# A change to a kernel

A Trainium2 kernel in Tile. Each change is traced through the code before it is run; then its result is given, and at the end why.

## The inputs

From the reference program:

~~~python
D_MODEL = 1024
BATCH = 1
SEQ = 512
DEPTH = 4
N_MIXERS = 4
N_A = (DEPTH + 3) // 4
N_B = (DEPTH + 2) // 4
N_C = (DEPTH + 1) // 4
N_D = DEPTH // 4
HEAD_DIM = 64
NORM_EPS = 1e-5
FFN_HIDDEN = ((8 * D_MODEL + 3 * 256 - 1) // (3 * 256)) * 256
RW_HEADS = D_MODEL // HEAD_DIM
RW_N = HEAD_DIM
RW_DECAY_LORA = 64
RW_AAA_LORA = 64
RW_GATE_LORA = 128
RW_GN_EPS = 64e-5
SW_Q_HEADS = 16
SW_KV_HEADS = 2
SW_GROUP = SW_Q_HEADS // SW_KV_HEADS
SW_WINDOW = 128
SW_BLOCK = 128
ROPE_THETA = 10000.0
SG_CHUNK = 128
SG_WIDTH = 2 * D_MODEL
SG_GROUPS = 16
SG_GROUP_DIM = SG_WIDTH // SG_GROUPS
GLA_HEADS = 4
GLA_DK = D_MODEL // 2
GLA_DV = D_MODEL
GLA_HK = GLA_DK // GLA_HEADS
GLA_HV = GLA_DV // GLA_HEADS
GLA_GATE_LORA = 16
GLA_TAU = 16.0
GLA_CHUNK = 64
kernel_name = 'hybrid_interleaved_rwkv7_swa_sgu_gla'
~~~

The reference program's inputs, by name, type and shape:

~~~text
x: float32 [1, 512, 1024]
positions: int32 [1, 512]
norm_mix: float32 [4, 1024]
norm_ffn: float32 [4, 1024]
ffn_w_in: float32 [4, 1024, 5632]
ffn_w_out: float32 [4, 2816, 1024]
norm_final: float32 [1024]
rw_mu: float32 [1, 6, 1024]
rw_w_rkv: float32 [1, 3, 1024, 1024]
rw_w0: float32 [1, 1024]
rw_w1: float32 [1, 1024, 64]
rw_w2: float32 [1, 64, 1024]
rw_a0: float32 [1, 1024]
rw_a1: float32 [1, 1024, 64]
rw_a2: float32 [1, 64, 1024]
rw_g1: float32 [1, 1024, 128]
rw_g2: float32 [1, 128, 1024]
rw_k_k: float32 [1, 1024]
rw_k_a: float32 [1, 1024]
rw_r_k: float32 [1, 16, 64]
rw_gn_g: float32 [1, 1024]
rw_gn_b: float32 [1, 1024]
rw_w_o: float32 [1, 1024, 1024]
sw_w_qkv: float32 [1, 1024, 1280]
sw_b_qkv: float32 [1, 1280]
sw_sinks: float32 [1, 16]
sw_w_o: float32 [1, 1024, 1024]
sw_b_o: float32 [1, 1024]
sg_w_in: float32 [1, 1024, 4096]
sg_b_in: float32 [1, 4096]
sg_ln_g: float32 [1, 2048]
sg_ln_b: float32 [1, 2048]
sg_w_s: float32 [1, 16, 128, 128]
sg_b_s: float32 [1, 16, 128]
sg_w_o: float32 [1, 2048, 1024]
sg_b_o: float32 [1, 1024]
gla_w_in: float32 [1, 1024, 3088]
gla_w_a2: float32 [1, 16, 512]
gla_b_a: float32 [1, 512]
gla_gn_g: float32 [1, 1024]
gla_w_o: float32 [1, 1024, 1024]
~~~

## The kernel

This version passes the check below. Parts that the changes do not touch are left out, as marked.

~~~python
import bisect
import math
import re
from contextlib import ExitStack
import concourse.bass as bass
import concourse.tile as tile
from concourse import mybir
F32 = mybir.dt.float32
F32R = mybir.dt.float32r
I32 = mybir.dt.int32
AF = mybir.ActivationFunctionType
ALU = mybir.AluOpType
AX = mybir.AxisListType
PSUM = bass.MemoryType.PSUM
P = 128
S = 512
D = 1024
KT = D // P
HID = 2816
# ... lines 20 to 24 left out
WIDTHS = (512, 512, 512, 512, 384, 384)
# ... lines 26 to 32 left out
class View:
    def __init__(self, buf, dims, p0, lo, steps):
        self.buf, self.dims, self.p0, self.lo, self.steps = buf, dims, p0, lo, steps
# ... lines 36 to 42 left out
        return math.prod(n for n, _ in self.dims[1:])
# ... lines 44 to 51 left out
        dims, p0, lo = [], self.p0, self.lo
# ... lines 53 to 62 left out
    def rearrange(self, pattern, **sizes):
        left, right = [[g.strip("()").split() for g in re.findall(r"\([^)]*\)|\S+", x)] for x in pattern.split("->")]
        at = {}
        for g, (n, s) in zip(left, self.dims):
            known = math.prod(sizes.get(w, 1) for w in g)
            for w in reversed(g):
                m = sizes[w] if w in sizes else n // known
                at[w] = (m, s)
                s *= m
        dims = []
        for g in right:
            n, s = at[g[-1]]
            for w in reversed(g[:-1]):
                assert at[w][0] == 1 or at[w][1] == n * s, pattern
                n *= at[w][0]
            dims.append((n, s))
        return self.derive(dims, lambda t: t.rearrange(pattern, **sizes))
    def unsqueeze(self, axis):
        return self.derive(self.dims[:axis] + [(1, 0)] + self.dims[axis:], lambda t: t.unsqueeze(axis))
    def to_broadcast(self, shape):
        return self.derive([(n, s if n == m else 0) for (m, s), n in zip(self.dims, shape)], lambda t: t.to_broadcast(shape))
# ... lines 84 to 130 left out
    def tile(self, shape, dtype, name):
        b = Buf(self, shape, dtype, name)
        self.bufs_made.append(b)
        dims, s = [], 1
        for n in reversed(shape[1:]):
            dims.insert(0, (n, s))
            s *= n
        return View(b, [(shape[0], 0)] + dims, 0, 0, ())
# ... lines 139 to 145 left out
class Program:
# ... lines 147 to 150 left out
        self.tc, self.ops, self.last = tc, [], None
        nc = tc.nc
        self.tensor, self.vector, self.scalar = Engine(self, "PE", nc.tensor), Engine(self, "DVE", nc.vector), Engine(self, "ACT", nc.scalar)
# ... lines 154 to 158 left out
    def add(self, eng, call, cost, lat):
# ... lines 160 to 170 left out
        self.last = op
        return op
    def record(self, eng, what, args, kw):
# ... lines 174 to 190 left out
        for v, w in [(v, False) for v in reads] + [(v, True) for v in writes]:
# ... lines 192 to 196 left out
            p0, p1, lo, hi = v.box()
# ... lines 198 to 212 left out
        columns = sum(v.free() == 1 and v is not views[0] and n > 1 for v in views)
# ... lines 214 to 373 left out
        for _ in range(n):
# ... lines 375 to 391 left out
    def count(self, work, span, t, cost, columns):
# ... lines 393 to 396 left out
        part = min(1.0, ((n + 1) * span - t) / cost)
# ... lines 398 to 407 left out
class K:
    def __init__(self, prog, d, es):
# ... lines 410 to 412 left out
        self.sm = self.pool("sm", 2)
        self.ps = self.pool("ps", 8, space=PSUM)
        nc, c = self.nc, self.const
        self.ident = c.tile([P, P], F32, name="ident")
# ... lines 417 to 435 left out
    def weight_pools(self, raw, part, es=None, **kw):
# ... lines 437 to 459 left out
        for n, (r, _) in vec_rows().items():
# ... lines 461 to 468 left out
    def pair(self):
        return self.slot(F32R), self.slot(F32R)
    def bank(self):
        return self.ps.tile([P, S], F32, name="ps")
    def weights(self, view, nk, n, pool=False):
        nc = self.nc
        raw = self.wr.tile([P, 1024], F32, name="wraw")
        hi = self.wh.tile([P, 1024], F32R, name="whi")
        lo = self.wl.tile([P, 1024], F32R, name="wlo")
# ... lines 478 to 487 left out
    def mm3(self, out, ah, al, bh, bl, start, stop):
        mm = self.nc.tensor.matmul
        mm(out, ah, bh, start=start, stop=False, skip_group_check=True)
        mm(out, ah, bl, start=False, stop=False, skip_group_check=True)
        mm(out, al, bh, start=False, stop=stop, skip_group_check=True)
    def gemm(self, w, x, evac, ncol=P):
        ps = self.bank()
        hi, lo = self.weights(w, KT, ncol)
# ... lines 496 to 506 left out
        runs = [ks[i:i + 2] for i in range(0, len(ks), 2)]
# ... lines 508 to 525 left out
    def finish(self, half, nh):
# ... lines 527 to 529 left out
        for b in bs:
            sq = self.slot()
# ... lines 532 to 560 left out
    def parts(self, ts):
        out = []
        for t in ts:
            n = t.shape[-1]
            hi, lo = self.pair()
# ... lines 566 to 587 left out
        for _ in range(3):
# ... lines 589 to 591 left out
    def rcol(self, b0=0, b1=NB):
        nc = self.nc
        ms, col = [self.sm.tile([P, NB], F32, name=n)[:, :b1 - b0] for n in ("ms", "rcol")]
# ... lines 595 to 599 left out
    def token_squares(self):
        nc = self.nc
        ss, ms = self.sm.tile([P, 2 * NB], F32, name="ss2"), self.sm.tile([P, NB], F32, name="ms")
        st, mv = self.lay.tile([P, 2, 6], F32, name="xst"), self.lay.tile([P, 2], F32, name="xmv")
# ... lines 604 to 619 left out
    def rstd(self, ms=None):
        nc = self.nc
        if ms is None:
            col = self.rcol()
        else:
            col = self.sm.tile([P, NB], F32, name="rcol")
# ... lines 626 to 629 left out
        bc = self.slot()
        if ms is None:
            nc.vector.tensor_copy(bc, ps)
            return col, bc
        nc.scalar.copy(bc, ps)
        return ps, bc
# ... lines 636 to 651 left out
    def ffn(self, i, g_next):
        nc, d = self.nc, self.d
        col = self.rcol()
        neg = self.sm.tile([P, NB], F32, name="ncol")
        nc.vector.tensor_scalar(neg, col, -1.0, None, op0=ALU.mult)
# ... lines 657 to 659 left out
        for n, part in enumerate(PARTS):
            gs = {}
            for kh, j in enumerate(part):
                w = d['ffn_w_a'][i, j] if j < 4 else d['ffn_w_b'][i, j - 4]
                blocks.append((n, kh, gs, self.hidden(w, WIDTHS[j], x, col, neg, gs, kh)))
        for m, (n, kh, gs, steps) in enumerate(blocks):
            for _ in steps:
                pass
            if kh:
                if m + 1 < len(blocks):
                    for _ in range(2):
# ... lines 671 to 674 left out
        at = {v: k for k, v in self.LEFT.items()}
        return self.parts(q[at[key]] if key in at else self.combine(q, key))
    def out_fast(self, *a):
        for _ in self.out_steps(*a):
            pass
    def out_steps(self, w, nsub, x, last):
# ... lines 681 to 683 left out
        for name, ps in self.seven(w, S, x, nsub):
            for half, nh, sign in where[name]:
# ... lines 686 to 688 left out
                if last and name in ('m2', 'm6', 'm7', 'm4'):
                    self.finish(half, nh)
            yield
    def seven(self, w, W, x, nsub=4, rows=False):
        nc = self.nc
        m = 1024 // W
        us = [(k, min(m, nsub - k)) for k in range(0, nsub, m)] if rows else [(k, min(2, nsub - k)) for k in range(0, nsub, 2)]
        def load(q):
            t = []
            for k, n in us:
                raw = self.wr.tile([P, 1024], F32, name="wraw")[:, :n * W]
                nc.sync.dma_start(raw, w[q][:, k * W:(k + n) * W])
                t.append(raw)
            return t
        def add(a, q):
            for (k, n), t in zip(us, a):
                nc.gpsimd.dma_start(t, w[q][:, k * W:(k + n) * W], accum_op=ALU.add)
        def mm(key, ps, raw, first, last):
            xs = x(key)
            for u, (k0, n) in enumerate(us):
                hi = self.wh.tile([P, 1024], F32R, name="whi")[:, :n * W]
                lo = self.wl.tile([P, 1024], F32R, name="wlo")[:, :n * W]
                self.split(raw[u], hi, lo)
                if rows:
                    for j in range(W // P):
                        for k in range(n):
                            xh, xl = xs[(k0 + k) // 2]
                            t = slice((k0 + k) % 2 * 256, (k0 + k) % 2 * 256 + 256)
                            c = slice(k * W + j * P, k * W + (j + 1) * P)
                            self.mm3(ps[:, j * 256:(j + 1) * 256], hi[:, c], lo[:, c], xh[:, t], xl[:, t],
                                     first and k0 + k + j == 0, last and k0 + k == nsub - 1)
                    continue
                for b in range(2):
                    for k in range(n):
                        if callable(xs):
                            (xh, xl), t = xs(k0 + k), slice(b * P, (b + 1) * P)
                        else:
                            (xh, xl), t = xs[u], slice(k * 256 + b * P, k * 256 + (b + 1) * P)
                        c = slice(k * W, (k + 1) * W)
                        self.mm3(ps[b], xh[:, t], xl[:, t], hi[:, c], lo[:, c], first and k0 + k == 0, last and k0 + k == nsub - 1)
        banks = lambda: self.bank() if rows else [self.bank()[:, :W] for _ in range(2)]
        a = load(0)
        p = banks()
        mm('x11', p, a, True, True)
# ... lines 733 to 735 left out
        mm('x12', s, e, True, True)
        yield 'm2', s
        b = load(2)
        add(b, 0)
        r = banks()
        mm('s5', r, b, True, True)
        yield 'm5', r
        c = load(3)
        add(b, 3)
        t = banks()
        mm('s3', t, c, True, True)
        yield 'm3', t
        add(c, 2)
        mm('s6', p, b, False, True)
        yield 'm6', p
        mm('s7', p, c, False, True)
        yield 'm7', p
        add(b, 1)
        mm('x22', p, b, False, True)
        yield 'm4', p
    def hidden(self, w, W, x, col, neg, gs, kh):
        nc = self.nc
        got, gate = {}, {}
        def copy(ps):
            e = [self.slot()[:, :W] for _ in range(2)]
            for b in range(2):
                nc.scalar.copy(e[b], ps[b])
            return e
        def give(up, half):
# ... lines 765 to 767 left out
            for j0 in range(0, W // P, 2):
                ps = self.bank()
                n = min(2, W // P - j0)
                for j in range(n):
                    for b in range(2):
                        nc.tensor.transpose(ps[:, (j * 2 + b) * P:(j * 2 + b + 1) * P], up[b][:, (j0 + j) * P:(j0 + j + 1) * P], self.ident)
                t = self.more()[:, :n * 256]
                nc.scalar.copy(t, ps[:, :n * 256])
                gs.setdefault((kh, half), []).append(t)
        for name, ps in self.seven(w, W, x):
            if name in ('m1', 'm5'):
                got[name] = copy(ps)
            elif name == 'm2':
                gate[0] = got['m1']
                for b in range(2):
                    nc.vector.tensor_add(gate[0][b], ps[b], gate[0][b])
                    nc.scalar.activation(gate[0][b], gate[0][b], AF.Silu, scale=col[:, b:b + 1])
            elif name == 'm3':
                got[name] = [self.slot()[:, :W] for _ in range(2)]
# ... lines 787 to 795 left out
            else:
                gate[1] = [self.slot()[:, :W] for _ in range(2)]
                for b in range(2):
                    nc.scalar.activation(gate[1][b], ps[b], AF.Silu, scale=col[:, b + 2:b + 3])
                give(got['m5'], 1)
            yield
    def out_proj(self, w, x, last=True):
        for nh in range(2):
            c = slice(nh * S, nh * S + S)
            def ev(b, ps):
                self.nc.vector.tensor_add(self.h[b][:, c], ps, self.h[b][:, c])
                if last and b % 2:
                    self.finish(b // 2, nh)
            self.gemm_tok(w, nh * S, x, ev, last and nh == 1 and len(x) >= 4)
    def rope_tables(self):
# ... lines 811 to 820 left out
        for nm, off in (("cos", 0.25), ("sin", 0.0)):
            n = self.slot()
            nc.vector.tensor_scalar(n, ang, 0.15915494309189535, off, op0=ALU.mult, op1=ALU.add)
            nc.vector.tensor_scalar(n, n, magic, None, op0=ALU.add)
            nc.vector.tensor_scalar(n, n, magic, off, op0=ALU.subtract, op1=ALU.subtract)
            r = self.slot()
            nc.vector.scalar_tensor_tensor(r, n, -6.28125, ang, op0=ALU.mult, op1=ALU.add)
            nc.vector.scalar_tensor_tensor(r, n, -0.0019350051879882812, r, op0=ALU.mult, op1=ALU.add)
            nc.vector.scalar_tensor_tensor(r, n, -3.0199159819567e-07, r, op0=ALU.mult, op1=ALU.add)
            nc.vector.tensor_scalar(r, r, 3.1415925, -3.1415925, op0=ALU.min, op1=ALU.max)
            nc.scalar.activation(r, r, AF.Sin)
            res.append(r)
# ... lines 833 to 836 left out
    def rwkv(self, g, g_next, slots):
        nc, d = self.nc, self.d
        ex, inner, early, wide, tall = [ExitStack() for _ in range(5)]
        keepers = self.pool("rk", 16, ex)
        self.rw = self.pool("rw", 1, inner)
        one = lambda name, dt=F32, w=S: self.rw.tile([P, w], dt, name=name)
        vt = [[one(f"v{b}{c}") for c in range(2)] for b in range(NB)]
        twa, tg = one("twa"), one("tg")
        lp = self.pool("lp", 2, inner)
        keep, sel, rs = one("keep"), one("sel", w=30), one("kkrs", w=NB * 16)
# ... lines 847 to 854 left out
        nc.vector.memset(sel, 0.0)
        nc.vector.memset(sel[:64, 14:15], 1.0)
        nc.vector.memset(sel[64:, 15:16], 1.0)
        near, rbc = self.rstd(ms)
        xx = []
        def mixed(c, k):
            t = tp.tile([P, S], F32, name="t")
            x = xp.tile([P, S], F32R, name="slot"), xp.tile([P, S], F32R, name="slot")
            nc.vector.scalar_tensor_tensor(t, xx[k], v['rw_mu'](c * KT + k), hn[k], op0=ALU.mult, op1=ALU.add)
            self.split(t, *x)
            return x
        def lora(c, w, m, out, f):
            hi, lo = self.weights(w, KT, m)
            ps = self.bank()
            for k in range(KT):
                self.mm3(ps[:m], hi[:, k, :], lo[:, k, :], *mixed(c, k), k == 0, k == KT - 1)
            nc.scalar.activation(out, ps[:m], f)
        rf, kf = [[keepers.tile([P, S], F32, name="rk") for _ in range(KT)] for _ in range(2)]
        ps = [self.bank() for _ in range(KT)]
        for k in range(KT):
# ... lines 875 to 877 left out
            nc.vector.tensor_sub(b[:, 1:], hn[k][:, :S - 1], hn[k][:, 1:])
            nc.vector.tensor_scalar(b[:, 0:1], hn[k][:, 0:1], -1.0, None, op0=ALU.mult)
            xx.append(b)
            hi, lo = self.weights(d['rw_w_k'][k * P:(k + 1) * P, :], 1, D)
            x = mixed(2, k)
            for n in range(KT):
                c = slice(n * P, (n + 1) * P)
                self.mm3(ps[n], hi[:, 0, c], lo[:, 0, c], *x, k == 0, k == KT - 1)
        for n in range(KT):
            nc.scalar.copy(kf[n], ps[n])
        heads = self.bank()
        for n in range(KT):
            sq = tp.tile([P, S], F32, name="t")
            nc.scalar.activation(sq, kf[n], AF.Square, scale=v['rw_k_k'](n))
            nc.tensor.matmul(heads[:16], sel[:, 14 - 2 * n:30 - 2 * n], sq, start=n == 0, stop=n == KT - 1)
        x = [mixed(0, k) for k in range(KT)]
        for n in range(KT):
            self.gemm(d['rw_w_r'][n], x, lambda ps: nc.scalar.copy(rf[n], ps))
            if n == 1:
                hs = tp.tile([P, S], F32, name="t")
                nc.scalar.copy(hs[:16], heads[:16])
                ps = self.bank()
                for b in range(NB):
                    nc.tensor.transpose(ps[:, b * 16:(b + 1) * 16], hs[:16, b * P:(b + 1) * P], self.ident[:16, :16])
                hc = self.sm.tile([P, NB * 16], F32, name="kkss")
                nc.vector.tensor_scalar(hc, ps[:, :NB * 16], 1e-24, None, op0=ALU.max)
                self.rsqrt(rs, hc)
            if n == 0:
                lora(1, d['rw_w1'], 64, twa[:64], AF.Tanh)
            if n == 2:
                lora(4, d['rw_a1'], 64, twa[64:], AF.Identity)
            if n == 4:
                lora(5, d['rw_g1'], P, tg, AF.Sigmoid)
        x = [mixed(3, k) for k in range(KT)]
        tall.close()
        cp = self.pool("cp", 1, early)
        mk = cp.tile([P, 7 * 64 + 1], F32, name="mk")
        nc.sync.dma_start(mk, d['rw_masks'])
        m = lambda j: mk[:, j * 64:(j + 1) * 64]
        self.mk = dict(prod=mk[:, :2 * P], low=(m(4), m(5)), b16=m(6), odd=mk[:, 7 * 64:])
# ... lines 918 to 926 stand in the diff
        def ahead(n):
            cs = slice(n * 256, n * 256 + 256)
            wa, g2 = lp.tile([P, 256], F32, name="wa"), lp.tile([P, 256], F32, name="g2")
            nc.sync.dma_start(wa[:64], d['rw_w2'][0][:, cs])
            nc.sync.dma_start(wa[64:], d['rw_a2'][0][:, cs])
            nc.sync.dma_start(g2, d['rw_g2'][0][:, cs])
            half = slice((n % 2) * 256, (n % 2) * 256 + 256)
            sb = dict(n=n, pairs=(2 * n, 2 * n + 1), cs=cs, wa=wa, g2=g2, v=[vt[b][n // 2][:, half] for b in range(NB)])
            subs.append(sb)
            self.rwkv_prepare(sb, rf, kf, twa, keep, sel, rs, ka1)
            for hf in range(2):
                self.rwkv_products(sb, hf)
            self.rwkv_inverse(sb)
            self.rwkv_direct(sb)
        ahead(0)
        for c in range(2):
            self.gemm_tok(d['rw_w_v'], c * S, x, lambda b, ps: nc.scalar.copy(vt[b][c], ps))
        wide.close()
        self.pl.update({m: self.pool(m, c, late, side="right") for m, c in LATE})
        oo = []
        for n in range(4):
            if n < 3 and ORDER:
                ahead(n + 1)
            sb = subs[n]
            sb['oo'] = [(keepers.tile([P, S], F32R, name="rk"), keepers.tile([P, S], F32R, name="rk")) for _ in range(2)]
            oo += sb['oo']
            self.rwkv_chain(sb, tg)
            if n < 3 and not ORDER:
                ahead(n + 1)
        self.load_h()
        self.rwkv_out_proj(oo, 0, 6)
        late.close()
        early.close()
        inner.close()
        self.stream(slots)
        self.begin(g_next)
        self.out_proj(d['rw_w_o'][6 * P:, :], oo[6:])
        ex.close()
    def rwkv_out_proj(self, oo, k0, k1):
        nc = self.nc
        W = 256
        for n in range(D // W):
            c = slice(n * W, (n + 1) * W)
            ps = [self.bank() for _ in range(2)]
            for k in range(k0, k1, 2):
                raw, hi, lo = self.part("et"), self.part("et", F32R), self.part("et", F32R)
                nc.sync.dma_start(raw.rearrange("p (k n) -> p k n", k=2), self.d['rw_w_o'][k * P:(k + 2) * P, c].rearrange("(k p) n -> p k n", p=P))
                nc.scalar.copy(hi, raw)
                nc.vector.tensor_sub(lo, raw, hi)
                for b in range(NB):
                    o, t = ps[b // 2][:, (b % 2) * W:(b % 2 + 1) * W], slice(b * P, (b + 1) * P)
                    for j in range(2):
                        r = slice(j * W, (j + 1) * W)
                        xh, xl = oo[k + j]
                        self.mm3(o, xh[:, t], xl[:, t], hi[:, r], lo[:, r], k + j == k0 and b % 2 == 0, k + j == k1 - 1)
            for b in range(NB):
                nc.vector.tensor_add(self.h[b][:, c], ps[b // 2][:, (b % 2) * W:(b % 2 + 1) * W], self.h[b][:, c])
    def part(self, name, dt=F32, w=S):
        p = self.pl[name]
        return p.tile([P, w], dt, name="slot" if p is self.big else name)
    def rwkv_prepare(self, sb, rf, kf, twa, keep, sel, rs, ka1):
        nc, v = self.nc, self.v
        C, G = 64, 2
        NC = S // C
        DEC = math.exp(-0.5)
        col = lambda j: slice(j * P, (j + 1) * P)
        sb['pend'] = pend = self.sm.tile([P, G, NC], F32, name="pend")
        sb['bonus'] = bonus = self.sm.tile([P, NB, G, 2], F32, name="bonus")
        sb['qk'], sb['kb'], sb['kn'] = [], [], []
        rs3 = rs.rearrange("p (b j) -> p b j", b=NB)
        ew = []
        for i, p in enumerate(sb['pairs']):
            sw, a = self.part("ew"), self.part("ew")
            ew.append((sw, a))
            for t, q, nm in ((sw, slice(0, 64), 'rw_w0'), (a, slice(64, P), 'rw_a0')):
                ps = self.bank()
                nc.tensor.matmul(ps, sb['wa'][q, col(i)], twa[q], start=True, stop=True)
                nc.scalar.activation(t, ps, AF.Sigmoid, bias=v[nm](p))
        for i, p in enumerate(sb['pairs']):
            sw, a = ew[i]
            qk, kb = [self.hp.tile([P, 2 * S], F32, name="h") if sb['n'] % 2 == 0 else self.part("qk", w=2 * S) for _ in range(2)]
            sb['qk'].append(qk)
            sb['kb'].append(kb)
# ... lines 1010 to 1012 left out
            e, ei, kk, wide, kn = [self.part("et") for _ in range(5)]
            nc.vector.tensor_tensor_scan(sw, keep, sw, 0.0, op0=ALU.mult, op1=ALU.add)
            nc.scalar.activation(e, sw, AF.Exp, scale=-DEC)
            nc.scalar.activation(ei, sw, AF.Exp, scale=DEC)
            nc.scalar.copy(wide.rearrange("p (b h d) -> p b h d", b=NB, h=2), rs3[:, :, 2 * p:2 * p + 2].unsqueeze(3).to_broadcast([P, NB, 2, 64]))
            nc.vector.tensor_copy(pend[:, i, :], self.blocks(e, NC)[:, :, C - 1])
            ps = self.bank()
            for b in range(NB):
                nc.tensor.transpose(ps[:, col(b)], wide[:, col(b)], self.ident)
            nc.vector.scalar_tensor_tensor(kk, kf[p], v['rw_k_k'](p), ps, op0=ALU.mult, op1=ALU.mult)
            nc.vector.tensor_mul(inner(qk)[:, :, :, 1:], nat(kk)[:, :, :, 1:], nat(e)[:, :, :, :C - 1])
            nc.vector.tensor_copy(inner(qk)[:, :, :, 0], nat(kk)[:, :, :, 0])
            nc.scalar.activation(kn, a, AF.Identity, scale=v['rw_k_a'](p), bias=ka1[:, p:p + 1])
# ... lines 1026 to 1030 left out
            nc.vector.tensor_mul(outer(qk), nat(rf[p]), nat(e))
            sb['kn'].append(kn)
        ps = self.bank()
        for i in range(G):
            nc.tensor.matmul(ps[:4], sel[:, 14 - 2 * i:18 - 2 * i], sb['kn'][i], start=i == 0, stop=i == G - 1)
        row = self.part("et")
        nc.scalar.copy(row[:4], ps[:4])
        ps = self.bank()
        for b in range(NB):
            nc.tensor.transpose(ps[:, b * 4:b * 4 + 4], row[:4, col(b)], self.ident[:4, :4])
        nc.vector.tensor_copy(bonus.rearrange("p b g h -> p (b g h)"), ps[:, :16])
    def rwkv_products(self, sb, hf):
        nc, mk = self.nc, self.mk
        two = lambda t: t.rearrange("p (b c) -> p b c", b=2)
        if hf == 0:
            sb['pr'] = self.part("pr" if sb['n'] % 2 else "pa", w=8 * S)
        for i in range(2):
            ps = [self.bank(), self.bank()]
            for c in range(4):
                t = slice((hf * 4 + c) * P, (hf * 4 + c + 1) * P)
                for h in range(2):
                    q = slice(h * 64, (h + 1) * 64)
                    nc.tensor.matmul(ps[h][:, c * P:(c + 1) * P], sb['kb'][i][q, t], sb['qk'][i][q, t], start=c == 0, stop=True, skip_group_check=True)
            for h in range(2):
                j = hf * 4 + i * 2 + h
                nc.vector.tensor_mul(two(sb['pr'][:, j * S:(j + 1) * S]), two(ps[h]), mk['prod'].unsqueeze(1).to_broadcast([P, 2, 2 * P]))
    def rwkv_inverse(self, sb):
        nc, mk = self.nc, self.mk
        col = lambda j: slice(j * P, (j + 1) * P)
        zx = self.part("et")
# ... lines 1061 to 1064 left out
        for k in range(4):
            r, o = slice(k * 32, k * 32 + 32), k % 2 * 32 + (P if k < 2 else 64)
            nc.vector.scalar_tensor_tensor(zx4[r, :, 0, :], z3[r, o + 16:o + 32, :], mk['odd'][r], z3[r, o:o + 16, :],
                                           op0=ALU.mult, op1=ALU.add)
        n, tt, tmp = self.part("et"), self.part("et"), self.part("et")
# ... lines 1070 to 1072 left out
        for i in range(1, 16):
            w = tmp[:, :2 * i * i].rearrange("p (b j m) -> p b j m", b=2, j=i)
            nc.vector.tensor_mul(w, n4[:, i, :, :i].unsqueeze(2).to_broadcast([P, 2, i, i]), t4[:, :, :i, :i])
            nc.vector.tensor_reduce(t4[:, :, :i, i], w, axis=AX.X, op=ALU.add)
        tx = self.part("et")
        nc.vector.transpose(tx, tt)
        tu = tx.rearrange("p (j u) -> p u j", j=16)
        b16 = mk['b16'].rearrange("p (b j) -> p b j", b=4).unsqueeze(1).to_broadcast([P, 8, 4, 16])
        eight = lambda t: t.rearrange("p (u c) -> p u c", u=8)
        halves = [(slice(0, 64), j) for j in range(8)], [(slice(64, P), j) for j in range(8)]
        blocks = [x for pair in zip(*halves) for x in pair]
        part = lambda t, r, j: t[r, j * 64:(j + 1) * 64]
        sb['inv'] = []
        for k in range(2):
            zk = lambda r, j: z[r, k * 2048 + j * 256 + (64 if r.start else P):][:, :64]
            t0, u = self.part("mt"), self.part("mt")
            src = tu[:, k * 8:k * 8 + 8, :].unsqueeze(2).to_broadcast([P, 8, 4, 16])
            nc.vector.tensor_mul(t0.rearrange("p (u b j) -> p u b j", u=8, b=4), src, b16)
            for lv in range(2):
                ps = self.bank()
                for r, j in blocks:
                    nc.tensor.matmul(part(ps, r, j), part(t0 if lv == 0 else u, r, j), self.ident[r, r], start=True, stop=True)
                if lv == 0:
                    nc.scalar.copy(u, ps)
                else:
                    t0 = self.part("mt")
                    nc.scalar.copy(t0, ps)
                ps = self.bank()
                for r, j in blocks:
                    nc.tensor.matmul(part(ps, r, j), zk(r, j), part(t0, r, j), start=True, stop=True)
                q = self.part("mt")
                nc.vector.tensor_mul(eight(q), eight(ps), mk['low'][lv].unsqueeze(1).to_broadcast([P, 8, 64]))
                ps = self.bank()
                for r, j in blocks:
                    nc.tensor.matmul(part(ps, r, j), part(q, r, j), part(u, r, j), start=True, stop=True)
                u2 = self.part("iv" if lv else "mt")
                nc.vector.tensor_add(u2, u, ps)
                u = u2
            sb['inv'].append(u)
    def rwkv_direct(self, sb):
        nc = self.nc
        for i in range(2):
            ps = [self.bank() for _ in range(2)]
            for bb in range(2):
                kt, tp = self.part("mt"), self.bank()
                for j in range(4):
                    t = (bb * 4 + j) * P
                    nc.tensor.transpose(tp[:, j * P:(j + 1) * P], sb['qk'][i][:, t:t + P], self.ident)
                nc.scalar.copy(kt, tp)
                for b in range(2):
                    for h in range(2):
                        for c, ru in ((0, slice(64, P)), (1, slice(0, 64))):
                            o, j = (b * 2 + c) * P + h * 64, i * 4 + h * 2 + b
                            nc.tensor.matmul(ps[c][h * 64:(h + 1) * 64, (bb * 2 + b) * 64:(bb * 2 + b + 1) * 64], kt[ru, o:o + 64],
                                             sb['inv'][bb][ru, j * 64:(j + 1) * 64], start=True, stop=True)
            inner = sb['qk'][i].rearrange("p (b x c) -> p b x c", b=NB, x=4)
            for c in range(2):
                nc.scalar.copy(inner[:, :, 1 + c, :], ps[c][:, :NB * 64].rearrange("p (b c) -> p b c", b=NB))
    def rwkv_chain(self, sb, tg):
        nc, mk = self.nc, self.mk
        C, G, W = 64, 2, 256
        col = lambda j: slice(j * P, (j + 1) * P)
        hc = lambda i, h: slice(i * P + h * 64, i * P + (h + 1) * 64)
        mm = lambda *a, **k: nc.tensor.matmul(*a, skip_group_check=True, **k)
# ... lines 1137 to 1149 stand in the diff
            w1 = self.part("wu", w=W)
# ... lines 1151 to 1157 stand in the diff
                for i in range(G):
# ... lines 1159 to 1224 stand in the diff
    def row(self, ap, n=S):
        t = self.slot()
        self.nc.sync.dma_start(t[:, :n], ap.partition_broadcast(P).rearrange("p o n -> p (o n)"))
        return t[:, :n]
    def blocks(self, t, n=NB):
        return t.rearrange("p (b c) -> p b c", b=n)
    def swa(self, g_next):
        nc, d, v = self.nc, self.d, self.v
        w = d['sw_w_qkv']
        x = self.operand()
        cos, sin = self.rope_tables()
        sink = self.lay.tile([P, 16], F32, name="sink")
        nc.sync.dma_start(sink, d['sw_sinks'].partition_broadcast(P).rearrange("p o s -> p (o s)"))
        mask = self.lay.tile([P, 2, P], F32, name="mask")
        nc.gpsimd.memset(mask, 0.0)
        nc.gpsimd.affine_select(mask[:, 0, :], mask[:, 0, :], [[1, P]], ALU.is_gt, -1e30, base=0, channel_multiplier=-1)
        nc.gpsimd.affine_select(mask[:, 1, :], mask[:, 1, :], [[-1, P]], ALU.is_ge, -1e30, base=0, channel_multiplier=1)
        _, rbc = self.rstd()
        self.add_row(d['sw_b_o'])
        self.begin(g_next)
        def project(n, dst):
            def ev(ps):
                nc.vector.tensor_mul(dst, ps, rbc)
                nc.scalar.activation(dst, dst, AF.Identity, bias=v['sw_b_qkv'](n))
            self.gemm(w[n], x, ev)
        def rope(src, dst):
            t, rot = self.slot(), self.slot()
            for j in range(4):
                nc.sync.dma_start(rot[j * 32:j * 32 + 32], src[(j ^ 1) * 32:(j ^ 1) * 32 + 32])
            nc.gpsimd.tensor_mul(t, src, cos)
            nc.vector.tensor_mul(dst, rot, sin)
            nc.vector.tensor_add(dst, dst, t)
        kr, kk = self.slot(), self.slot()
        project(8, kr)
        rope(kr, kk)
        kd = [self.slot(), self.slot()]
        for j in range(2):
            for o in range(2):
                nc.scalar.copy(kd[j][o * 64:(o + 1) * 64, :], kk[j * 64:(j + 1) * 64, :])
        vr, vt = self.slot(), self.slot()
        project(9, vr)
        ps = self.bank()
        for b in range(NB):
            nc.tensor.transpose(ps[:, b * P:(b + 1) * P], vr[:, b * P:(b + 1) * P], self.ident)
        nc.vector.tensor_copy(vt, ps)
        oo = [self.pair() for _ in range(KT)]
        for kv in range(2):
            q = []
            for n in range(4):
                qr = self.slot()
                q.append(self.slot())
# ... lines 1276 to 1280 left out
    def attend(self, kv, b, q, kd, vt, sink, mask, oo):
        nc = self.nc
        lo = 0 if b else 1
        t = slice(b * P, (b + 1) * P)
        sc = [self.slot() for _ in range(4)]
        s4 = [s.rearrange("p (i k c) -> p i k c", i=2, k=2) for s in sc]
        sv = lambda h: s4[(h % 2) * 2 + h // 4][:, (h // 2) % 2, lo:, :]
        mx, nm, sm, se = [self.sm.tile([P, 8], F32, name=n) for n in ("mx", "nm", "smx", "se")]
        pick = lambda m, par, j: m[:, 4 * j + par:4 * j + par + 3:2]
        for j in range(2):
            ps = [self.bank().rearrange("p (i k c) -> p i k c", i=2, k=2) for _ in range(2)]
            for i in range(2):
                for par in range(2):
                    hs = slice(par * 64, (par + 1) * 64)
                    nc.tensor.matmul(ps[par][:, i, lo:, :], q[j * 2 + i][hs, t], kd[hs, (b - 1 + lo) * P:(b + 1) * P], start=True, stop=True)
            for par in range(2):
                sj = s4[par * 2 + j][:, :, lo:, :]
                nc.vector.scalar_tensor_tensor(sj, ps[par][:, :, lo:, :], 0.125, mask[:, lo:, :].unsqueeze(1).to_broadcast([P, 2, 2 - lo, P]),
                                               op0=ALU.mult, op1=ALU.add)
                nc.vector.tensor_reduce(pick(mx, par, j), sj, axis=AX.XY, op=ALU.max)
# ... lines 1301 to 1304 left out
        for h in range(8):
            nc.scalar.activation(sv(h), sv(h), AF.Exp, bias=nm[:, h:h + 1], accum_out=sm[:, h:h + 1])
        nc.vector.tensor_add(sm, sm, se)
        nc.vector.reciprocal(sm, sm)
        for par in range(2):
            for j in range(2):
                w = (2 - lo) * P
                sj = sc[par * 2 + j].rearrange("p (i w) -> p i w", i=2)[:, :, lo * P:]
                nc.gpsimd.tensor_mul(sj, sj, pick(sm, par, j).unsqueeze(2).to_broadcast([P, 2, w]))
        po = self.bank()
        for kb in range(lo, 2):
            pT = [self.slot(), self.slot()]
            for par in range(2):
                pp = self.bank()
                for i in range(4):
                    nc.tensor.transpose(pp[:, i * P:(i + 1) * P], s4[par * 2 + i // 2][:, i % 2, kb, :], self.ident)
                nc.scalar.copy(pT[par], pp)
# ... lines 1322 to 1326 left out
    def sgu(self, g_next):
# ... lines 1328 to 1331 left out
        tok = lambda nh, half: lambda k: tuple(t[:, half * 256:half * 256 + 256] for t in x[nh * 4 + k])
        def keys(key):
            if key not in made:
                made[key] = tok(*at[key]) if key in at else self.parts(self.combine(raw, key))
            return made[key]
        at = {v: k for k, v in self.LEFT.items()}
# ... lines 1338 to 1340 left out
        col, rbc = self.rstd()
        self.begin(g_next)
        st = self.lay.tile([P, NB, 4, 6], F32, name="st")
        vt = [[self.slot() for _ in range(4)] for _ in range(NB)]
        wst = [self.more() for _ in range(4)]
        neg = self.sm.tile([P, NB], F32, name="ncol")
        nc.vector.tensor_scalar(neg, col, -1.0, None, op0=ALU.mult)
        for blk in range(2):
            bb = [self.row(d['sg_b_in'][:, W2 + c * S:W2 + (c + 1) * S]) for c in (2 * blk, 2 * blk + 1)]
            for name, ps in self.seven(d['sg_w_v'][blk], S, keys):
                first = name in ('m1', 'm5', 'm4')
                last = name in ('m2', 'm6', 'm7', 'm4')
                for b in range(2):
                    for t, j in {'m1': [(b, 0)], 'm2': [(b, 0)], 'm5': [(b, 1), (b + 2, 1)], 'm3': [(b, 1)], 'm6': [(b, 1)], 'm7': [(b + 2, 1)],
                                 'm4': [(b + 2, 0)]}[name]:
                        o = vt[t][2 * blk + j]
                        nc.vector.scalar_tensor_tensor(o, ps[b], (neg if j else col)[:, t:t + 1], bb[j] if first else o, op0=ALU.mult, op1=ALU.add)
                        if last:
                            nc.scalar.activation(o, o, AF.Gelu)
                            nc.vector.bn_stats(st[:, t, 2 * blk + j, :], o)
        for c in range(4):
# ... lines 1362 to 1364 left out
            for j in range(4):
                nc.tensor.transpose(ps[:, j * P:(j + 1) * P], wr[:, j * P:(j + 1) * P], self.ident)
            nc.vector.tensor_mul(self.blocks(wst[c]), self.blocks(ps), up.unsqueeze(1).to_broadcast([P, 4, P]))
        mv = self.lay.tile([P, NB, 2], F32, name="mv")
        for b in range(NB):
            nc.vector.bn_aggr(mv[:, b, :], st[:, b, :, :])
        var = self.lay.tile([P, NB], F32, name="var")
        rs = self.lay.tile([P, NB], F32, name="lrs")
        nc.vector.tensor_scalar(var, mv[:, :, 1], EPS, None, op0=ALU.add)
        self.rsqrt(rs, var)
        shift = self.lay.tile([P, NB], F32, name="shift")
        nc.vector.scalar_tensor_tensor(shift, mv[:, :, 0], -1.0, rs, op0=ALU.mult, op1=ALU.mult)
        for c in range(4):
            for b in range(NB):
                o = vt[b][c]
                if b >= 2:
                    nc.scalar.activation(o, o, AF.Identity, scale=rs[:, b:b + 1], bias=shift[:, b:b + 1])
                else:
                    nc.vector.tensor_scalar(o, o, mv[:, b, 0:1], rs[:, b:b + 1], op0=ALU.subtract, op1=ALU.mult)
        shared = {}
        def gate(g, ys):
            u, sv = self.slot(), self.slot()
            def ev(ps):
                nc.vector.tensor_mul(u, ps, rbc)
                nc.scalar.activation(u, u, AF.Gelu, bias=v['sg_b_u'](g))
            self.gemm(d['sg_w_u'][g], x, ev)
            if g % 4 == 0:
                bs, rows, tbs = [self.slot() for _ in range(3)]
                nc.sync.dma_start(bs, d['sg_b_s'][:, g:g + 4, :].partition_broadcast(P).rearrange("p o g t -> p (o g t)"))
                ps = self.bank()
                nc.tensor.matmul(ps, self.onec.to_broadcast([P, P]), wst[g // 4], start=True, stop=True)
                nc.scalar.copy(rows, ps)
                shared['row'] = bs, rows, tbs
            bs, rows, tbs = shared['row']
            gs = slice((g % 4) * P, (g % 4 + 1) * P)
# ... lines 1400 to 1403 left out
            nc.vector.scalar_tensor_tensor(tb, rows[:, gs], v['sg_ln_b'](g), bs[:, gs], op0=ALU.mult, op1=ALU.add)
            nc.vector.scalar_tensor_tensor(self.blocks(sv), self.blocks(ps), v['sg_ln_g'](g), tb.unsqueeze(1).to_broadcast([P, NB, P]),
                                           op0=ALU.mult, op1=ALU.add)
            kh, j = g % 8 // 4, g % 4
            for half in range(2):
                t = slice(half * 256, half * 256 + 256)
                if j % 2 == 0:
                    ys.setdefault((kh, half), []).append(self.slot())
# ... lines 1412 to 1435 left out
    def gla(self, g_next):
        nc, d, v = self.nc, self.d, self.v
        H, DV, C = 4, 256, 64
        NC = S // C
# ... lines 1440 to 1449 left out
        col, rbc = self.rstd()
# ... lines 1451 to 1453 left out
        neg = self.sm.tile([P, NB], F32, name="ncol")
        nc.vector.tensor_scalar(neg, col, -1.0, None, op0=ALU.mult)
        scale = lambda t, c: (neg if c else col)[:, t:t + 1]
        self.begin(g_next)
        al = self.slot()[:16, :]
        hi, lo = self.weights(d['gla_w_al'], KT, 16)
        ps = self.bank()
        for half in range(2):
            for k in range(KT):
                xh, xl = whole[half][k // 4][k % 4 // 2]
                t = slice(k % 2 * 256, k % 2 * 256 + 256)
                self.mm3(ps[:16, half * 256:half * 256 + 256], hi[:, k, :], lo[:, k, :], xh[:, t], xl[:, t], half + k == 0, k == KT - 1)
        nc.vector.tensor_mul(al, ps[:16], rbc[:16])
        q, at, kt = [], [], []
        dc = self.lay.tile([P, H, NC], F32, name="dc")
        twos = lambda t: t.rearrange("p (j c) -> p j c", c=2)
        def scores(pr):
            two, kh = [], []
            for half in range(2):
                u = pr * 2 + half
                t, z, eb, ei = [self.slot() for _ in range(4)]
                ps = self.bank()
                for i in range(2):
                    hd, c = pr * 2 + i, slice(i * 256, i * 256 + 256)
                    nc.tensor.matmul(ps[:, c], wa[:, hd * P:(hd + 1) * P], al[:, half * 256:half * 256 + 256], start=i == 0, stop=True,
                                     skip_group_check=True)
                for i in range(2):
                    hd, c = pr * 2 + i, slice(i * 256, i * 256 + 256)
                    nc.vector.tensor_scalar(z[:, c], ps[:, c], v['gla_b_a'](hd), 0.0, op0=ALU.add, op1=ALU.min)
                    nc.scalar.activation(t[:, c], ps[:, c], AF.Abs, bias=v['gla_b_a'](hd))
                nc.scalar.activation(t, t, AF.Exp, scale=-1.0)
                nc.scalar.activation(t, t, AF.Ln, bias=1.0)
                nc.vector.tensor_sub(z, z, t)
                nc.vector.tensor_tensor_scan(t, keep, z, 0.0, op0=ALU.mult, op1=ALU.add)
                nc.scalar.activation(eb, t, AF.Exp, scale=1.0 / 16)
                nc.scalar.activation(ei, t, AF.Exp, scale=-1.0 / 16)
                nc.vector.tensor_copy(dc[:, u, :], self.blocks(eb, NC)[:, :, C - 1])
                d2 = twos(dc[:, u, :])
                first = self.sm.tile([P, NB], F32, name="dc0")
                nc.vector.tensor_copy(first, d2[:, :, 0])
                nc.vector.tensor_mul(d2[:, :, 0], d2[:, :, 0], d2[:, :, 1])
                for e, r in ((eb, rbq), (ei, rbk)):
                    nc.gpsimd.tensor_mul(self.blocks(e, 2), self.blocks(e, 2), r[:, half * 256:half * 256 + 256].unsqueeze(1).to_broadcast([P, 2, 256]))
                two.append((eb, ei, first))
                q.append(self.more())
                at.append(self.more())
                kt.append(self.more())
                kh.append(self.slot())
            q0, q1 = self.slot(), self.slot()
            def att(half):
# ... lines 1504 to 1506 left out
                nc.scalar.copy(chunk(q[u], 0), chunk(near, 0))
                nc.vector.tensor_mul(chunk(q[u], 1), chunk(near, 1), two[half][2].unsqueeze(2).to_broadcast([P, NB, C]))
                ps = self.bank()
                for b in range(NB):
                    t_ = slice(b * P, (b + 1) * P)
# ... lines 1512 to 1542 left out
        for _ in range(LEAD):
# ... lines 1544 to 1582 left out
        part = lambda ts, hd, b: ts[hd // 2 * 2 + b // 2][:, (hd % 2 * 2 + b % 2) * P:][:, :P]
        def attend(b):
            po = [self.bank(), self.bank()]
            ss, rs = self.sm.tile([P, H], F32, name="ss"), self.sm.tile([P, H], F32, name="grs")
            new = [self.slot(), self.slot()] if b < NB - 1 else None
            for hd in range(H):
# ... lines 1589 to 1603 left out
                sq = self.slot()
# ... lines 1605 to 1642 left out
    def store(self):
        nc = self.nc
        for half in range(2):
            col = self.rcol(half * 2, half * 2 + 2)
# ... lines 1647 to 1676 left out
def arrays(inputs):
# ... lines 1678 to 1697 left out
    block = lambda w, j: quarters(w, (0, D // 2), (starts[j], HID + starts[j]), WIDTHS[j])
    a['ffn_w_a'] = np.stack([np.stack([block(w, j) for j in range(4)]) for w in w_in])
    a['ffn_w_b'] = np.stack([np.stack([block(w, j) for j in (4, 5)]) for w in w_in])
    part = lambda w, p: quarters(w, (starts[p[0]], starts[p[1]]), (0, S), S)
# ... lines 1702 to 1716 left out
    half = (0, D // 2)
# ... lines 1718 to 1738 left out
    for n, st in enumerate(stages):
# ... lines 1740 to 1774 left out
~~~

## The check

Each version is built for the chip and then run in the instruction-level simulator with its race detector on. The run must end, and the outputs must be finite and agree with the reference within bounds. A version can fail by a data race, a semaphore race, a deadlock, NaN or inf, wrong values, a read of memory that it has not written, or a refusal by the build. The simulator fills memory that was never written with NaN and refuses most reads of bytes that still belong to an earlier tile. Tile gives a tile its slot at its first write; tiles of one tag take their slots in the order in which the code first writes them, while other ready work may be reordered; a deadlock over slots is found when the kernel is built. The race detector takes semaphore waits and drains, with what follows from them, as order. Queue order serves between TensorE's matmuls and transposes, except in the row-tile case below; on another engine it does not order a compute instruction's write after an earlier compute instruction's read, whatever the distance. It also counts as data races, when nothing orders them, two engines on one PSUM bank and 32-partition quadrant, reads included; two matmuls from different row tiles of one tiling mode into one bank and quadrant; and two Pool instructions in which different Q7 cores both read or both write the same 16 partitions, the cores being counted from each operand's start partition. A wait on an engine's compute instruction covers its earlier compute instructions. Most reads of SBUF or PSUM bytes last written under another tensor's name are refused, padding included.

## Change 1, to the kernel above

~~~diff
--- before.py
+++ after.py
@@ -918,9 +918,13 @@
         ka1 = cp.tile([P, KT], F32, name="ka1")
         for p in range(KT):
             nc.vector.tensor_scalar(ka1[:, p:p + 1], v['rw_k_a'](p), -1.0, 1.0, op0=ALU.mult, op1=ALU.add)
-        self.st = [[cp.tile([P, 256], F32, name=f"st{c}{j}") for j in range(3)] for c in range(2)]
-        for t in self.st[0] + self.st[1]:
-            nc.gpsimd.memset(t, 0.0)
+        self.st = [[cp.tile([P, P], F32, name=f"st{c}{j}") for j in range(3)] for c in range(2)]
+        self.sel = sel
+        self.center = cp.tile([P, P], F32, name="center")
+        nc.vector.memset(self.center, 0.0)
+        for h in (slice(0, 64), slice(64, P)):
+            nc.vector.memset(self.center[h, h], -1.0 / 64)
+        nc.vector.tensor_add(self.center, self.center, self.ident)
         self.pl = {n: self.pool(n, c, early) for n, c in EARLY}
         late, subs = ExitStack(), []
         self.pl["et"] = self.pl["mt"] = xp
@@ -1137,13 +1141,15 @@
         lo, hi = slice(0, 64), slice(64, P)
         halves = (lo, hi), (hi, lo)
         heads = [(i, h) for i in range(G) for h in range(2)]
-        block = lambda t, h: t.rearrange("p (g x c) -> p g x c", g=G, x=2)[h * 64:(h + 1) * 64, :, h, :]
+        half = lo, hi
+        hd = lambda i: slice(i * 64, (i + 1) * 64)
+        pair = lambda t: t.rearrange("p (i d) -> p i d", i=G)
         st = None
         for b in range(NB):
             unit = lambda i, h: i * 4 + h * 2 + b % 2
             pc = lambda i, h, c, q: sb['pr'][:, (b // 2) * 2048 + unit(i, h) * 256 + c * P + q * 64:][:, :64]
             inv = lambda i, h: sb['inv'][b // 2][:, unit(i, h) * 64:(unit(i, h) + 1) * 64]
-            ab, xb = self.bank(), self.bank()
+            ab, ub = self.bank(), self.bank()
             for i, h in heads:
                 for c, (rv, ru) in enumerate(halves):
                     mm(ab[ru, hc(i, h)], pc(i, h, c, 1 - c)[rv], sb['v'][b][rv, hc(i, h)], start=i + h == 0, stop=True)
@@ -1151,7 +1157,7 @@
             nc.scalar.copy(w1, ab[:, :W])
             for i, h in heads:
                 for c, (rv, ru) in enumerate(halves):
-                    mm(xb[:, c * W:(c + 1) * W][ru, hc(i, h)], inv(i, h)[ru], w1[ru, hc(i, h)], start=i + h == 0, stop=False)
+                    mm(ub[ru, hc(i, h)], inv(i, h)[ru], w1[ru, hc(i, h)], start=i + h == 0, stop=st is None and c == 0)
             tok = self.part("tok")
             ps = self.bank()
             for c in range(2):
@@ -1159,66 +1165,71 @@
                     nc.tensor.transpose(ps[:, col(c * 2 + i)], sb['kb'][i][:, col(b * 2 + c)], self.ident)
             nc.scalar.copy(tok, ps)
             if b % 2 == 0:
-                y = self.part("out")
+                yf = self.part("out")
+            y = self.bank()
             for c, (rv, ru) in enumerate(halves):
                 last = b == NB - 1 and c == 1
-                x = xb[:, c * W:(c + 1) * W]
+                ty = lambda i: slice(i * P + c * 64, i * P + (c + 1) * 64)
                 vu = self.part("vu", w=W)
                 nc.scalar.copy(vu[rv], sb['v'][b][rv])
+                if st is not None:
+                    for i, h in heads:
+                        mm(ub[ru, hc(i, h)], sb['qk'][i][half[h], (b * 4 + 1 + c) * 64:][:, :64], st[half[h], hd(i)], start=False, stop=True)
+                nc.scalar.copy(vu[ru], ub[ru, :W])
                 if not last:
-                    pb = self.bank()[:, :W]
+                    pb = self.bank()
                     if st is not None:
-                        for i in range(G):
-                            mm(pb[:, col(i)], self.ident, st[:, col(i)], start=i == 0, stop=False)
+                        for h in range(2):
+                            mm(pb[half[h], :P], self.ident[:, half[h]], st, start=True, stop=False)
+                    for i, h in heads:
+                        mm(pb[half[h], hd(i)], tok[:, col(c * 2 + i)][:, half[h]], vu[:, hc(i, h)], start=st is None and i == 0, stop=True)
+                    ns = self.st[sb['n'] % 2][(2 * b + c) % 3]
+                    nc.vector.tensor_mul(pair(ns), pair(pb[:, :P]), sb['pend'][:, :, 2 * b + c].unsqueeze(2).to_broadcast([P, G, 64]))
+                for i, h in heads:
+                    mm(y[half[h], ty(i)], vu[:, hc(i, h)], pc(i, h, c, c), start=c + i == 0, stop=st is None)
                 if st is not None:
-                    for i in range(G):
-                        mm(x[:, col(i)], sb['qk'][i][:, col(b * 2 + c)], st[:, col(i)], start=False, stop=False)
-                nc.scalar.copy(vu[ru], x[ru])
-                if not last:
-                    for i in range(G):
-                        mm(pb[:, col(i)], tok[:, col(c * 2 + i)], vu[:, col(i)], start=st is None and i == 0, stop=True)
-                    ns = self.st[sb['n'] % 2][(2 * b + c) % 3]
-                    for h in range(2):
-                        pend = sb['pend'][h * 64:(h + 1) * 64, :, 2 * b + c].unsqueeze(2).to_broadcast([64, G, 64])
-                        nc.vector.tensor_mul(block(ns, h), block(pb, h), pend)
-                for i, h in heads:
-                    mm(x[rv, hc(i, h)], pc(i, h, c, c), vu[:, hc(i, h)], start=False, stop=True)
-                nc.scalar.copy(y[rv, (b % 2) * W:(b % 2 + 1) * W], x[rv])
+                    for i, h in heads:
+                        mm(y[half[h], ty(i)], st[half[h], hd(i)], sb['qk'][i][half[h], (b * 4 + 3 * c) * 64:][:, :64], start=False, stop=True)
                 if not last:
                     st = ns
+            nc.scalar.copy(yf.rearrange("p (i t) -> p i t", i=G)[:, :, b % 2 * P:][:, :, :P], y[:, :W].rearrange("p (i t) -> p i t", i=G))
             if b % 2:
-                self.rwkv_out(sb, b // 2, y, tg)
+                self.rwkv_out(sb, b // 2, yf, tg)
     def rwkv_out(self, sb, hf, y, tg):
         nc = self.nc
         H, W = 8, 256
-        hd = lambda t: t.rearrange("p (h c) -> p h c", h=H)
         bc = lambda t, n=H: t.unsqueeze(2).to_broadcast([P, n, 64])
-        mean, var, rs = [self.sm.tile([P, H], F32, name=n) for n in ("gmean", "gvar", "grs8")]
+        var, rs = [self.sm.tile([P, H], F32, name=n) for n in ("gvar", "grs8")]
         sq, bv = self.part("out"), self.part("out")
         for j in range(2):
             b = hf * 2 + j
             bo = sb['bonus'][:, b].rearrange("p g h -> p (g h)")
             four = lambda t: t.rearrange("p (h c) -> p h c", h=4)
             nc.gpsimd.tensor_mul(four(bv[:, j * W:(j + 1) * W]), four(sb['v'][b]), bc(bo, 4))
-        nc.vector.tensor_reduce(mean, hd(y), axis=AX.X, op=ALU.add)
-        nc.vector.tensor_scalar(mean, mean, 1.0 / 64, None, op0=ALU.mult)
-        nc.vector.tensor_sub(hd(y), hd(y), bc(mean))
-        nc.scalar.activation(sq, y, AF.Square)
-        nc.vector.tensor_reduce(var, hd(sq), axis=AX.X, op=ALU.add)
-        nc.vector.tensor_scalar(var, var, 1.0 / 64, 64e-5, op0=ALU.mult, op1=ALU.add)
+        yc, rt, bt, gt = [self.bank() for _ in range(4)]
+        nc.tensor.matmul(yc, self.center, y, start=True, stop=True)
+        nc.scalar.activation(sq, yc, AF.Square)
+        nc.scalar.copy(y, yc)
+        vs = self.bank()
+        for j in range(4):
+            nc.tensor.matmul(vs[:, j * 2:j * 2 + 2], sq[:, j * P:(j + 1) * P], self.sel[:, 14:16], start=j == 0, stop=True, skip_group_check=True)
+        nc.vector.tensor_scalar(var, vs[:, :H], 1.0 / 64, 64e-5, op0=ALU.mult, op1=ALU.add)
         self.rsqrt(rs, var)
-        nc.vector.tensor_mul(hd(y), hd(y), bc(rs))
-        yt, bt, gt = [self.bank() for _ in range(3)]
-        for t, x in ((yt, y), (bt, bv)):
-            for i in range(2):
-                for j in range(2):
-                    nc.tensor.transpose(t[:, (i * 2 + j) * P:(i * 2 + j + 1) * P], x[:, j * W + i * P:j * W + (i + 1) * P], self.ident)
+        for j in range(4):
+            for h in range(2):
+                nc.tensor.matmul(rt[h * 64:(h + 1) * 64, j * P:(j + 1) * P], rs[:, j * 2 + h:j * 2 + h + 1].to_broadcast([P, 64]), self.ident,
+                                 start=j == 0, stop=True, skip_group_check=True)
+        for i in range(2):
+            for j in range(2):
+                nc.tensor.transpose(bt[:, (i * 2 + j) * P:(i * 2 + j + 1) * P], bv[:, j * W + i * P:j * W + (i + 1) * P], self.ident)
         o = self.part("out")
         for i, p in enumerate(sb['pairs']):
             c = slice(i * W, (i + 1) * W)
             nc.tensor.matmul(gt[:, c], sb['g2'][:, i * P:(i + 1) * P], tg[:, hf * W:(hf + 1) * W], start=True, stop=True)
-            nc.scalar.activation(o[:, c], yt[:, c], AF.Identity, scale=self.v['rw_gn_g'](p), bias=self.v['rw_gn_b'](p))
-        nc.vector.tensor_add(o, o, bt)
+            nc.vector.scalar_tensor_tensor(o[:, c], rt[:, c], self.v['rw_gn_g'](p), y[:, c], op0=ALU.mult, op1=ALU.mult)
+        for i, p in enumerate(sb['pairs']):
+            c = slice(i * W, (i + 1) * W)
+            nc.vector.scalar_tensor_tensor(o[:, c], bt[:, c], self.v['rw_gn_b'](p), o[:, c], op0=ALU.add, op1=ALU.add)
         nc.vector.tensor_mul(o, o, gt)
         for i in range(2):
             self.split(o[:, i * W:(i + 1) * W], sb['oo'][i][0][:, hf * W:(hf + 1) * W], sb['oo'][i][1][:, hf * W:(hf + 1) * W])
~~~

### Trace

1. Hunks.
- Hunk 1: `self.st` tiles shrink from [128, 256] to [128, 128] and lose their GpSimd memset. New `self.center` [128, 128] in `cp`.
- Hunk 2: `half`, `hd`, `pair` replace `block`; bank `xb` becomes `ub`.
- Hunk 3: the `inv` matmuls write `ub[ru, hc(i, h)]`.
- Hunk 4: the state products become per-head matmuls on `half[h]` into `ub`, `pb` and a new bank `y`; one copy into `yf`.
- Hunk 5: `rwkv_out` centres by matmul (`yc`), sums squares in `vs`, broadcasts `rs` into `rt`.

2. Removed memset. Is `st` read unwritten? `ns` is written whole by `tensor_mul(pair(ns), pair(pb[:, :P]), ...)`. At b=0, c=0, `pb[half[h], hd(i)]` over the four heads covers partitions 0-127 and columns 0-127. `st = ns` precedes every read. The memset carried no wait that is still needed, since Tile draws the edges of `ns` itself.

3. Written-bits in `ub`. With `halves = (lo, hi), (hi, lo)`, c=0 has ru=hi and c=1 has ru=lo. Head (0,0) has `start=True` on both halves, which clears partitions 64-127, then 0-63. Later heads use columns 64, 128, 192 and overwrite there. The state matmuls then add with `start=False`. At b=0, c=0 there is no state term, and `stop` is set accordingly. The copy `vu[ru] <- ub[ru, :W]` reads columns 0-255, all written.

4. Written-bits in `pb` and `y`. For `pb` with a state, `self.ident[:, half[h]]` starts each half over columns 0-127 and the `tok` matmuls add. Without one, `i == 0` starts each half, and i=1 overwrites columns 64-127. For `y`, `start=c + i == 0` fires for (0,0) and (0,1) at c=0. `ty(i)` gives columns 0-63 and 128-191 at c=0, then 64-127 and 192-255 at c=1. Each region is overwritten once and then, where there is a state, receives the state term, so the flags hold.

5. Row tiles into `ub` under `inv`. For c=0 the operands `inv[hi]`, `w1[hi]` are row tile 64 and write partitions 64-127. For c=1 row tile 0 writes partitions 0-63. Different row tiles meet different quadrants, which the rule permits.

6. Row tiles into `ub` under the state term. The new line is `mm(ub[ru, hc(i, h)], sb['qk'][i][half[h], ...][:, :64], st[half[h], hd(i)], start=False, stop=True)`. K is 64, M is 64, and the row tile follows h while the output partitions follow c. Trip b=0, c=1, ru=lo:
- (0,0): operands at partitions 0-63, output `ub[0:64, 0:64]`.
- (0,1): operands at partitions 64-127, output `ub[0:64, 64:128]`.
- (1,0): row tile 0, `ub[0:64, 128:192]`.
- (1,1): row tile 64, `ub[0:64, 192:256]`.

All four are 64x64 tiles into one bank, quadrants 0 and 1, with alternating row tiles. At b=2, c=0 the same happens on quadrants 2 and 3. The last trip, b=3, c=1, repeats the first.

7. Does anything order them? They are traced in one loop on TensorE with no instruction of another engine between them. All four read the same `st`, so a single wait on the DVE write of `ns`, ahead of the first, serves the four. They write one PSUM tile, and between two TensorE instructions Tile gives queue order only, which the check does not accept across row tiles. The Trainium skill, "PSUM — Partial Sum Buffer", states that writes from different row tiles of one tiling mode into one bank and quadrant collide, and that software must synchronise them. The removed line, `mm(x[:, col(i)], sb['qk'][i][:, col(b * 2 + c)], st[:, col(i)])`, contracted over all 128 rows against a block-diagonal state and had no row tiles. The kept code avoids the case on purpose: `rwkv_products` gives each h its own bank `ps[h]`, and `rwkv_direct` gives each ru its own `ps[c]`. The body of `Program.record` is left out. On the printed lines this is a race, first at n=0, b=0, c=1.

8. Row tiles into `y`. The state term `mm(y[half[h], ty(i)], st[half[h], ...], sb['qk'][i][half[h], ...])` has row tile and output half both equal to h, so the row tiles land in separate quadrants. The preceding `vu` matmuls contract over 128 rows, another tiling mode. In `pb` every matmul has K=128. Neither bank adds a conflict.

9. Indices into `qk`. Each b holds four 64-column blocks. `rwkv_direct` overwrites blocks 1 and 2, which the `ub` term reads as `b*4 + 1 + c`. The `y` term reads blocks 0 and 3 through `3*c`. The old read of `col(b*2 + c)` gave blocks (0,1) for c=0, output rows lo=rv and hi=ru, and blocks (2,3) for c=1, rows lo=ru and hi=rv. The new indices match; the largest is block 15, ending at column 1024. The `y` term is traced before `st = ns`, so it uses the old state, and three rotating tiles keep it alive.

10. Copy into `yf`. The destination is [128, 2, 128] at offset `b % 2 * 128` within each 256 columns. The source has the same shape. Two trips fill all 512 columns before `rwkv_out`.

11. `rwkv_out` values. `center` is symmetric, identity minus 1/64 per block, so `yc` is y less its head mean. Block j = i*2 + bb of `sq` against `sel[:, 14:16]` gives token sums per head in `vs[:, 2j + h]`, eight columns equal to H. `rt[h half, j block]` is `rs[:, 2j+h]` broadcast and transposed through `ident`, with one start per half at j=0. The transposes into `bt` use block i*2 + j, the same order. The result `(rt*g*y + bt + b) * gt` equals the old formula.

12. Legality and banks in `rwkv_out`. Each `scalar_tensor_tensor` takes one PSUM tensor. `yc` is read twice by ScalarE only; `vs`, `rt`, `bt`, `gt` only by VectorE after their writes. Five banks here, and `ab`, `ub`, `ps`, `y`, two `pb` in the chain, stay within eight. The broadcast stationary operand has the form of `self.onec.to_broadcast([P, P])` and element-aligned fp32 starts; the Trainium skill does not say more on a zero step there. SBUF in `cp` shrinks by 3072 − 512 = 2560 bytes per partition. The slot counts in `EARLY` and `LATE` are left out; the four "out" tiles are as many as before.

13. Weighing. Flags, indices and values hold, and no printed line gives the build a ground for refusal. The one fault is in steps 6 and 7: state matmuls from row tiles 0 and 64 into the same quadrants of `ub` with only queue order between them, on every schedule. The forecast is a PSUM bank conflict reported as a data race in the first chain block.

Verdict before the run: it fails with a data race (chance of passing: 12 in 100).

### Result

The version failed with a data race.

~~~text
PsumBankConflict: PSUM bank conflict (core 0): PE WRITE(ps_2173) and the earlier PE WRITE(ps_2173) both use PSUM bank 6, partitions 0-31, and nothing orders them: the earlier instruction is PE instruction #1175 and engine PE is only synchronized with PE instructions through #1164. PSUM collision: two Tensor Engine matmuls from different row tiles (stationary operands at SBUF partitions 0 and 64, tiling mode 64x64) write the same PSUM bank quadrant (partitions 0-63 and 0-63) without ordering. The PE array runs different row tiles of one tiling mode concurrently; on trn2 this is NRT error 1004 (PSUM_COLLISION) at 4 or more fp32 columns per matmul and silently wrong sums at 1-2 columns.
Prior Instruction I-2366 :  PE Matmult wait:S[DVE_49]>=308 out=[dt.float32@ps_2173_set:[[512, 64], [1, 64]]] in=[dt.float32@st00_2348_set:[[128, 64], [1, 64]], dt.float32@h_1370_set+128:[[1024, 64], [1, 64]]] start_tensor_calc=False stop_tensor_calc=True tile_size=(64, 64) tile_position=(0, 0) 
Current Instruction I-2367 :  PE Matmult out=[dt.float32@ps_2173_set+64:[[512, 64], [1, 64]]] in=[dt.float32@st00_2348_set+8192:[[128, 64], [1, 64]], dt.float32@h_1370_set+65664:[[1024, 64], [1, 64]]] start_tensor_calc=False stop_tensor_calc=True tile_size=(64, 64) tile_position=(64, 0) 
~~~

## Trying a fix

Steps 6 and 7 found it: I-2366 and I-2367 are the `ub` state terms of heads (0,0) and (0,1), row tiles 0 and 64, both on partitions 0-63 of `ps_2173`. Contracting over 128 rows with a zero-padded state copy leaves no row tiles, also against `inv`.

~~~diff
--- before.py
+++ after.py
@@ -920,4 +920,7 @@
             nc.vector.tensor_scalar(ka1[:, p:p + 1], v['rw_k_a'](p), -1.0, 1.0, op0=ALU.mult, op1=ALU.add)
         self.st = [[cp.tile([P, P], F32, name=f"st{c}{j}") for j in range(3)] for c in range(2)]
+        self.sd = [cp.tile([P, 256], F32, name=f"sd{c}") for c in range(2)]
+        for t in self.sd:
+            nc.vector.memset(t, 0.0)
         self.sel = sel
         self.center = cp.tile([P, P], F32, name="center")
@@ -1174,6 +1177,6 @@
                 nc.scalar.copy(vu[rv], sb['v'][b][rv])
                 if st is not None:
-                    for i, h in heads:
-                        mm(ub[ru, hc(i, h)], sb['qk'][i][half[h], (b * 4 + 1 + c) * 64:][:, :64], st[half[h], hd(i)], start=False, stop=True)
+                    for i in range(G):
+                        mm(ub[ru, col(i)], sb['qk'][i][:, (b * 4 + 1 + c) * 64:][:, :64], self.sd[1 - c][:, col(i)], start=False, stop=True)
                 nc.scalar.copy(vu[ru], ub[ru, :W])
                 if not last:
@@ -1186,4 +1189,7 @@
                     ns = self.st[sb['n'] % 2][(2 * b + c) % 3]
                     nc.vector.tensor_mul(pair(ns), pair(pb[:, :P]), sb['pend'][:, :, 2 * b + c].unsqueeze(2).to_broadcast([P, G, 64]))
+                    for h in range(2):
+                        sd = self.sd[c].rearrange("p (g x c) -> p g x c", g=G, x=2)[half[h], :, h, :]
+                        nc.vector.tensor_copy(sd, pair(ns)[half[h], :, :])
                 for i, h in heads:
                     mm(y[half[h], ty(i)], vu[:, hc(i, h)], pc(i, h, c, c), start=c + i == 0, stop=st is None)
~~~

Each state term now spans all 128 rows, a different tiling mode from the 64x64 `inv` matmuls; zeros off the diagonal blocks keep the heads apart. Step c writes `sd[c]` and reads `sd[1 - c]`, so two tiles alternate. They take 2048 bytes per partition of the 2560 that the change freed, and no bank. The risk is a second fault in `y` or `rwkv_out`, hidden until now, or the altered schedule; both seem less likely than a pass. Chance of passing: 80 in 100.

The patched version passed the check.

The run confirms that the patched version passes, though not on a chip. The patch cures the fault: the 128-row products on `sd` do the same sums without row tiles, rather than adding a wait. The `inv` matmuls keep row tiles 0 and 64, but these write separate quadrants of `ub`. It gives up the per-head products there and 2048 of the freed bytes, and adds two copies at each step except the last of a chain; compact `st` stays for `pb` and `y`. The memset and the copies were not tested apart.

## Why change 1 failed

Two matmuls from different row tiles of one tiling mode must not write one bank and quadrant unordered. The rule comes from the message and agrees with the Trainium skill, "PSUM — Partial Sum Buffer". At 64 columns, above the 4 that the message sets for error 1004, a chip would be harmed too (not run). Before the change the block-diagonal state let one 128-row matmul per `i` serve both heads.

The trace in hindsight. Steps 6 and 7 decided it, and the run bears them out. Step 1 miscounts: it lists five hunks where the diff has four, and the `rwkv_out` lines belong to the fourth.

Step 5 looks at the `inv` matmuls by themselves. At b=1, c=0 the `inv` matmuls of row tile 64 and the state terms of row tile 0 also write the same quadrants of `ub`, a pair that steps 6, 7 and 13 do not name. The message does not show whether a wait orders that pair; the patch removes it together with the named one.

Step 7 leaned on the left-out body of `Program.record`; the message shows no wait on I-2367. Step 12 leaned on the left-out `EARLY` and `LATE` counts and left the broadcast stationary operand open; the build accepted both. The patched version keeps the per-head state term into `y`, the carry into `pb` and the new `rwkv_out`, so its pass bears out steps 4, 8 and 11.

To carry over. When a change makes matmuls contract over part of the 128 rows from different start partitions, such as 0 and 64, tabulate row tile against output bank and quadrant for each, and include the other matmuls that write that bank; two row tiles of one tiling mode that write one bank and quadrant of one PSUM tile, with no instruction of another engine on that bank between them, have only queue order from Tile itself, and they collide unless a wait or an explicit drain orders them.
